# A change to a kernel

A Trainium2 kernel in raw Bass. Each change is traced through the code before it is run; then its result is given, and at the end why.

## The inputs

From the reference program:

~~~python
D_MODEL = 1024
BATCH = 1
SEQ = 256
DEPTH = 2
HEAD_DIM = 64
N_TOK_HEADS = 12
N_KV_HEADS = 3
GQA_GROUP = N_TOK_HEADS // N_KV_HEADS
N_MEM_HEADS = 4
N_MEM = 256
Q_W = N_TOK_HEADS * HEAD_DIM
KV_W = N_KV_HEADS * HEAD_DIM
QM_W = N_MEM_HEADS * HEAD_DIM
IN_W = Q_W + 2 * KV_W + QM_W
MIX_WIDTH = Q_W + QM_W
D_FF = -(-8 * D_MODEL // (3 * 256)) * 256
N_MIXERS = 3
BLOCK = 128
A_RADIUS = 128
C_GROUPS = ((128, 1), (512, 4), (2048, 16))
ROPE_THETA = 500000.0
ROPE_DIMS = HEAD_DIM // 4
AXIAL_THETA = 10000.0
GRID_W = 64
EPS = 1e-6
N_A = (DEPTH + 2) // N_MIXERS
N_B = (DEPTH + 1) // N_MIXERS
ATTN_SCALE = HEAD_DIM ** -0.5
Q_BLOCK = 128
D_FF_2 = 2816
NEG_BIG = -1e30
FORCE_SCORE = 1e9
A_HEADS = 6
A_Q_RANK = 192
A_KV_RANK = 128
A_NOPE = 64
A_ROPE = 32
A_V = 64
B_HEADS = 6
B_KV_GROUPS = 2
B_HPG = B_HEADS // B_KV_GROUPS
B_DH = 64
B_ROT = B_DH // 4
CMP_LEN = 32
CMP_STRIDE = 16
SLC_LEN = 64
SLC_TOPN = 16
WINDOW = 512
C_HEADS = 4
C_DH = 32
C_ROT = C_DH // 4
def setup_inputs(seed=0):
    out = dict(first_inputs(seed))
    for name, value in second_inputs(seed + 1).items():
        if name != "x":
            out[name + "_2"] = value
    return out
def setup_inputs(seed=0):
    import zlib
    import numpy as np
    out = dict(_drawn_inputs(seed))
    spreads = {}
    factors = {'mem_norm_g': 4.317,
     'attn_sink': 8.0,
     'qk_norm_g': 8.0,
     'g_ffn_pre': 2.711,
     'g_ffn_post': 3.699,
     'ffn1_norm_2': 8.0,
     'mix_norm_2': 7.398,
     'mla_q_norm_2': 8.0,
     'mla_kv_norm_2': 8.0,
     'nsa_pe_k_2': 8.0,
     'nsa_pe_v_2': 6.298,
     'nsa_phi_k1_2': 4.716,
     'nsa_phi_k2_2': 4.316,
     'diff_lq1_2': 8.0,
     'diff_lk1_2': 8.0,
     'diff_lq2_2': 8.0,
     'diff_lk2_2': 8.0,
     'diff_sub_norm_2': 55.524,
     'ffn2_norm_2': 8.0,
     'final_norm_2': 8.262}
    for name, (base, spread) in spreads.items():
        noise = np.random.default_rng([zlib.crc32(name.encode()), seed]).standard_normal(out[name].shape)
        drawn = base * np.exp(spread * noise) if base else spread * noise
        out[name] = jnp.asarray(drawn.astype(out[name].dtype))
    for name, factor in factors.items():
        out[name] = (out[name] * factor).astype(out[name].dtype)
    return out
~~~

## The kernel

This version passes the check below. Parts that the changes do not touch are left out, as marked.

~~~python
from contextlib import ExitStack
import concourse.bass as bass
from concourse import mybir
import numpy as np
F32 = mybir.dt.float32
F32R = mybir.dt.float32r
BF16 = mybir.dt.bfloat16
I32 = mybir.dt.int32
ALU = mybir.AluOpType
ACT = mybir.ActivationFunctionType
AX = mybir.AxisListType
P = 128
# ... lines 13 to 42 left out
FULL, CAUSAL, BAND = "full", "causal", "band"
# ... lines 44 to 74 left out
        self.name, self.sem, self.noted, self.n = name, sem, noted, 0
# ... lines 76 to 79 left out
    def at(self, key):
        return self.noted.get((self.name, key), 1)
class Unit:
    def __init__(self, q, k, first, end, value):
        self.q, self.k, self.first, self.end, self.value = q, k, first, end, value
# ... lines 85 to 176 left out
def build(nc, a, noted):
    with ExitStack() as ctx:
# ... lines 179 to 254 left out
        bank = [pair[i // 2][:, 512 * (i % 2):512 * (i % 2 + 1)] for i in range(4)] + [
            ctx.enter_context(nc.psum_tensor(f"bank{i}", [P, 512], F32)) for i in range(4, 8)]
# ... lines 257 to 274 left out
        def columns(w, first):
            return w[:, bass.ds(first, 256)].rearrange("(c p) n -> p c n", p=P)
        def rows(w, first):
            return w[bass.ds(first, 256), :].rearrange("(m p) n -> p m n", p=P)
        def plan_projection(w, parts):
            for first, _ in parts:
                units.append(columns(w, first))
# ... lines 282 to 291 left out
        for l in range(2):
            plan_projection(a["w_mem_kv"][l], ((0, 256), (256, 256)))
            for first, n in GROUPS1:
                for r in range(2):
                    units.append(a["w_in"][l][512 * r:512 * (r + 1), first:first + n]
# ... lines 297 to 340 left out
        rows_ready, turned, turned_hi, turned_lo = (
            sig(n) for n in ("rows_ready", "turned", "turned_hi", "turned_lo"))
# ... lines 343 to 363 left out
        def slot(i, first, last, lo=0, hi=SEQ):
            src, at = slot_home(i)
            return src[first:last, (i - at) * SEQ + lo:(i - at) * SEQ + hi]
# ... lines 367 to 374 left out
        def window_slots(w):
            src, first = slot_home(w.slot)
            at = (w.slot - first) * SEQ
# ... lines 378 to 450 left out
        def _(pool):
# ... lines 452 to 535 left out
            for l in range(2):
                norm(9 + 3 * l)
                if l:
                    pool.wait_ge(turned_lo.sem, turned_lo.at(("o2", 0, 7)))
# ... lines 540 to 587 left out
        def _(act):
# ... lines 589 to 618 left out
            def projection(u0, parts, col0, k0, j, after=None, home=None):
                n = norm_column(j)
                factor = [rstd[:, n + t:n + t + 1] for t in range(NT)]
                for k, (first, new) in enumerate(parts):
# ... lines 623 to 628 left out
                    col = col0 + first + 256 - new
# ... lines 630 to 635 left out
            def first_group(u0, l, g, between=()):
                n = norm_column(1 + 4 * l)
                first, width = GROUPS1[g]
# ... lines 639 to 649 left out
                for t in range(NT):
                    act.activation(proj[:, t, first:first + width], group_bank(g, t)[:, 0:width], ACT.Copy,
# ... lines 652 to 672 left out
            def ffn(f):
# ... lines 674 to 678 left out
                def group(g, p, first=False):
                    if not first:
# ... lines 681 to 945 left out
        def _(dve):
# ... lines 947 to 963 left out
            def turn_lo(name, j, to=xt):
                for p in range(4):
                    dve.wait_ge(turned_hi.sem, turned_hi.at((name, p)))
                    for e in range(2):
                        c = 2 * p + e
                        dve.scalar_tensor_tensor(lo_half(to, c), TURN[p][:, SEQ * e:SEQ * (e + 1)],
                                                 gain_t(j, c), hi_half(to, c).bitcast(F32), ALU.mult,
                                                 ALU.subtract)\
                           .then_inc(turned_lo.sem, turned_lo.mark((name, p)))
# ... lines 973 to 995 left out
            def ffn(f):
# ... lines 997 to 1002 left out
                def gates(g, p, first=False):
                    if not first:
# ... lines 1005 to 1147 left out
            def chunk_lo(key, c, src):
                dve.wait_ge(turned_hi.sem, turned_hi.at(key))
                dve.tensor_tensor(lo_half(xt, c), src[:, 0:SEQ], hi_half(xt, c).bitcast(F32), ALU.subtract)\
                   .then_inc(turned_lo.sem, turned_lo.mark(key))
# ... lines 1152 to 1204 left out
            for l in range(2):
# ... lines 1206 to 1228 left out
                def norm_heads(name, first=0, last=7):
# ... lines 1230 to 1247 left out
                    for i in range(first, last):
# ... lines 1249 to 1342 left out
            for l in range(2):
# ... lines 1344 to 1441 left out
                def compressed_out():
                    dve.wait_ge(small_mm.sem, small_mm.at(("cmp2", l)))
                    k3 = k_cmp[:, :].rearrange("p (i u n) -> p i u n", u=2, n=N_CMP)
                    for u, g, first, count in ((0, 0, 0, 2), (0, 1, 2, 1), (1, 0, 0, 1), (1, 1, 1, 2)):
                        rows_ = slice(HD * u, HD * (u + 1))
                        dve.tensor_copy(k3[rows_, first:first + count, u, :],
# ... lines 1448 to 1546 left out
        def _(pe):
# ... lines 1548 to 1550 left out
            def turn_piece(name, p, src=x, landed=None):
# ... lines 1552 to 1555 left out
                if name == ("mix", 0):
                    pe.wait_ge(turned_lo.sem, turned_lo.at(("mem", p)))
# ... lines 1558 to 1574 left out
                            last = pe.transpose(TURN[p][:, SEQ * e + P * t:SEQ * e + P * (t + 1)],
                                                x[:, t, P * c:P * (c + 1)], ident)
                        if t:
                            last.then_inc(turned.sem, turned.mark((name, p)))
            def turn(name, src=x, landed=None):
                for p in range(4):
                    turn_piece(name, p, src, landed)
            def three(out, hi, lo, w_h, w_l, first, last):
                pe.matmul(out, hi, w_h, start=first, stop=False)
                pe.matmul(out, lo, w_h, start=False, stop=False)
                return pe.matmul(out, hi, w_l, start=False, stop=last)
            def first_unit(out):
                for t in range(NT):
                    o = out[:, 256 * t:256 * (t + 1)]
                    if t == 0:
                        pe.wait_ge(hi_ready, 1)
                    for c in range(KC):
                        if t == 0 and c % 2 == 0:
                            pe.wait_ge(turned_hi.sem, turned_hi.at(("mem", c // 2)))
                        pe.matmul(o, xt_chunk(t, hi_half(memt, c)), w_hi[0][:, 256 * c:256 * (c + 1)],
                                  start=(c == 0), stop=False)
                    for c in range(KC):
                        if t == 0 and c % 2 == 0:
                            pe.wait_ge(turned_lo.sem, turned_lo.at(("mem", c // 2)))
                        pe.matmul(o, xt_chunk(t, lo_half(memt, c)), w_hi[0][:, 256 * c:256 * (c + 1)],
                                  start=False, stop=False)
                    if t == 0:
                        pe.wait_ge(lo_ready, 1)
                    for c in range(KC):
                        last = pe.matmul(o, xt_chunk(t, hi_half(memt, c)), w_lo[0][:, 256 * c:256 * (c + 1)],
                                         start=False, stop=(c == KC - 1))
                last.then_inc(unit_used, 1)
            def projection(u0, n, k0, src=xt, seq=0, pieces=None, before=None, banks=None):
                order = range(KC)
                for k in range(n):
                    s = (u0 + k) % RING
                    if before and k in before:
                        before[k]()
                    if u0 + k == 0:
                        first_unit(ACC[k0 % 4])
                        continue
                    pe.wait_ge(lo_ready, u0 + k + 1)
                    if seq + k >= 4:
                        pe.wait_ge(proj_out.sem, proj_out.at(("unit", u0 + k - 4)))
                    for t in range(NT):
                        for c in order:
                            if pieces and k == 0 and t == 0 and c % 2 == 0:
                                pe.wait_ge(turned_lo.sem, turned_lo.at((pieces, c // 2)))
                            out = (banks or ACC)[(k0 + k) % 4]
                            last = three(out[:, 256 * t:256 * (t + 1)],
                                         xt_chunk(t, hi_half(src, c)), xt_chunk(t, lo_half(src, c)),
                                         w_hi[s][:, 256 * c:256 * (c + 1)], w_lo[s][:, 256 * c:256 * (c + 1)],
                                         c == order[0], c == order[-1])
                    last.then_inc(unit_used, 1)
            def first_projection(u0, pieces, units_, windows):
                for k in units_:
                    s, g, r = (u0 + k) % RING, k // 2, k % 2
                    n = GROUPS1[g][1]
                    if k in windows:
                        windows[k]()
                    pe.wait_ge(lo_ready, u0 + k + 1)
                    if g and r == 0:
                        pe.wait_ge(proj_out.sem, proj_out.at(("unit", u0 + 1 if g == 2 else u0 - 1)))
                    for c in range(4):
                        if g == 0 and c % 2 == 0:
                            pe.wait_ge(turned_lo.sem, turned_lo.at((pieces, 2 * r + c // 2)))
                        for i, (x_part, w_part) in enumerate(((hi_half, w_hi), (lo_half, w_hi), (hi_half, w_lo))):
                            for t in range(NT):
                                last = pe.matmul(group_bank(g, t)[:, 0:n],
                                                 xt_chunk(t, x_part(xt, 4 * r + c)),
                                                 w_part[s][:, n * c:n * (c + 1)],
                                                 start=(r == 0 and c == 0 and i == 0),
                                                 stop=(r == 1 and c == 3 and i == 2))
                    last.then_inc(unit_used, 1)
            def ffn(f, pieces):
                u0 = ffns[f][0]
                base = NG * f
                def wide(u, i, out, first=False):
                    s = u % RING
                    pe.wait_ge(hi_ready, u + 1 + 6 * i)
# ... lines 1655 to 1662 stand in the diff
                    for c in range(KC):
                        for m in range(2):
                            last = pe.matmul(out[:, 512 * m + SEQ:512 * (m + 1)], w[1][:, c, P * m:P * (m + 1)],
                                             hi_half(xt, c), start=False, stop=(c == KC - 1))
                    return last
                def gate_up(u, i, g):
                    pe.wait_ge(gate_summed, base + g)
                    wide(u, i, G_B).then_inc(unit_used, 1)
                    pe.wait_ge(up_summed, base + g)
                    wide(u + 1, i, U_B).then_inc(unit_used, 1)
                def down(u, i, g, p, first, last_group):
                    s = u % RING
                    pe.wait_ge(lo_ready, u + 1 + 6 * i)
                    pe.wait_ge(hidden_lo, base + g + 1)
                    for i1 in range(2):
                        for i2 in range(NT):
                            t, b = (i1, i2) if last_group and f in (0, 1, 5) else (i2, i1)
                            for m in range(2):
                                lo = SEQ * m + P * t
                                last = three(ACC[2 * t + b][:, :], hid_hi[p][:, lo:lo + P],
                                             hid_lo[p][:, lo:lo + P],
                                             w_hi[s][:, D * m + 512 * b:D * m + 512 * (b + 1)],
                                             w_lo[s][:, D * m + 512 * b:D * m + 512 * (b + 1)],
                                             first and m == 0, last_group and m == 1)
                            if last_group and f == 5 and i1 + i2 < 2:
                                last.then_inc(quarter_used, 1)
                        if last_group and f < 5 and i1 == 0:
                            last.then_inc(half_used, 1)
                    last.then_inc(unit_used, 1)
                wide(u0, 0, G_B, True).then_inc(unit_used, 1)
                wide(u0 + 1, 0, U_B).then_inc(unit_used, 1)
                pe.wait_ge(prep_ready.sem, prep_ready.at(("diagonal", f)))
                pe.matmul(ACC[0][:, 0:SEQ], ones[:, :], rstd_diag, start=True, stop=True)\
                  .then_inc(small_mm.sem, small_mm.mark(("rstd rows", f)))
                gate_up(u0 + 2, 0, 1)
                pe.wait_ge(prep_ready.sem, prep_ready.at(("rstd rows", f)))
                down(u0 + 4, 0, 0, 0, True, False)
                with pe.Fori(0, 4) as i:
                    for j in range(2):
                        gate_up(u0 + 5 + 3 * j, i, 2 * i + j + 2)
                        down(u0 + 7 + 3 * j, i, 2 * i + j + 1, 1 - j, False, False)
                gate_up(u0 + 29, 0, 10)
                down(u0 + 31, 0, 9, 1, False, False)
                down(u0 + 32, 0, 10, 0, False, True)
            def bank_free(part, l, task):
                prev = part.before(task)
                if prev is None:
                    return
                if prev[0] == "windows":
                    sgn = heads_out[part.windows[prev[1]].by]
                    pe.wait_ge(sgn.sem, sgn.at((l, part is SECOND, prev[1])))
                elif prev[0] == "back":
                    pe.wait_ge(task_out_a.sem, task_out_a.at((l, *prev)))
                elif prev[0] == "forth":
                    pe.wait_ge(turned_lo.sem, turned_lo.at(("o2", l, prev[1])))
                else:
                    pe.wait_ge(task_out_v.sem, task_out_v.at((l, *prev)))
            def turn_windows(part, l, name, ready=()):
                w = part.windows[name]
                if name not in part.early and name not in part.opening:
                    bank_free(part, l, ("windows", name))
                elif name in part.early and part.early.index(name) >= 4:
                    prev = part.early[part.early.index(name) - 4]
                    sgn = heads_out[part.windows[prev].by]
                    pe.wait_ge(sgn.sem, sgn.at((l, part is SECOND, prev)))
                for sgn, key in ready:
                    pe.wait_ge(sgn.sem, sgn.at(key))
                for m, (src, col) in enumerate(w.sources):
                    for t in range(NT):
                        out = window_bank(part, name)[:, SEQ * m + P * t:SEQ * m + P * (t + 1)]
                        last = pe.transpose(out[0:w.rows, :], token_rows(src, t, col, w.rows), ident)
                last.then_inc(heads_turned.sem, heads_turned.mark((l, part is SECOND, name)))
            def out_half(l, second, u0, k, t):
                s = (u0 + k) % RING
                r, b = OUT_ROWS[second][k // 2], k % 2
                order = [c for c in (ORDER1, ORDER2)[second] if c // 4 == r]
                if t == 0:
                    pe.wait_ge(lo_ready, u0 + k + 1)
                for c in order:
                    if k % 2 == 0 and t == 0:
                        pe.wait_ge(turned_lo.sem, turned_lo.at((OUT[second], l, c)))
# ... lines 1744 to 1751 left out
            def attend(part, l, task_of, ready, last_unit, last_group=None):
                second = part is SECOND
                N = len(part.pairs)
                def scores(n):
# ... lines 1756 to 1768 left out
                    if masks:
                        for t in range(NT):
                            lo, width = scores_at(pr.kind, t)
                            first = 0 if pr.kind == BAND and t else 3 * P - width
                            for u in range(2):
                                pe.matmul(out[:, 512 * u + lo:512 * u + lo + width], ident_b[:, :],
                                          masks_b[:, first:first + width], start=(t == 0), stop=False)
                    for t in range(NT):
                        lo, width = scores_at(pr.kind, t)
                        for u, unit in enumerate(pr.units):
                            last = pe.matmul(out[:, 512 * u + lo:512 * u + lo + width],
                                             slot(unit.q, unit.first, unit.end, P * t, P * (t + 1)),
                                             slot(unit.k, unit.first, unit.end, 0, width),
# ... lines 1782 to 1799 left out
                def values(n):
# ... lines 1801 to 1803 left out
                    if k and (pr.opens or pr.factor and pr.factor[0] == "gate" and pr.factor[2] == 1):
# ... lines 1805 to 1807 left out
                        else:
                            pe.wait_ge(turned_lo.sem, turned_lo.at((OUT[second], l, c)))
# ... lines 1810 to 1819 left out
                    for t in range(NT):
                        first = P * t if pr.kind == CAUSAL else 0
                        for u, unit in enumerate(pr.units):
                            src, col = unit.value
                            last = pe.matmul(o[u][:, first:SEQ], token_rows(src, t, col, HD),
                                             probs_t[n % 2][:, 512 * u + SEQ * t:512 * u + SEQ * (t + 1) - first],
# ... lines 1826 to 1873 left out
            for l in range(2):
                if l == 0:
                    projection(u, 2, 0, memt, pieces="mem",
# ... lines 1877 to 1906 left out
            for l in range(2):
# ... lines 1908 to 2004 left out
                projection(u, 9, 1, pieces=("mix2", l),
# ... lines 2006 to 2045 left out
~~~

## The check

Each version is built for the chip and then run in the instruction-level simulator with its race detector on. The run must end, and the outputs must be finite and agree with the reference within bounds. A version can fail by a data race, a semaphore race, a deadlock, NaN or inf, wrong values, a read of memory that it has not written, or a refusal by the build. The simulator fills memory that was never written with NaN and refuses most reads of bytes that still belong to an earlier tile. The race detector takes semaphore waits and drains, with what follows from them, as order. Queue order serves between TensorE's matmuls and transposes, except in the row-tile case below; on another engine it does not order a compute instruction's write after an earlier compute instruction's read, whatever the distance. It also counts as data races, when nothing orders them, two engines on one PSUM bank and 32-partition quadrant, reads included; two matmuls from different row tiles of one tiling mode into one bank and quadrant; and two Pool instructions in which different Q7 cores both read or both write the same 16 partitions, the cores being counted from each operand's start partition. A wait on an engine's compute instruction covers its earlier compute instructions. Most reads of SBUF or PSUM bytes last written under another tensor's name are refused, padding included.

## Change 1, to the kernel above

~~~diff
--- before.py
+++ after.py
@@ -1655,8 +1655,8 @@
                     w = [v[s][:, :].rearrange("p (c n) -> p c n", c=KC) for v in (w_hi, w_lo)]
                     for j in range(2 * KC):
                         m, c = (j // KC, j % KC) if first else (j % 2, j // 2)
-                        if first and m == 0 and c % 2 == 0:
-                            pe.wait_ge(turned_lo.sem, turned_lo.at((pieces, c // 2)))
+                        if first and m == 0:
+                            pe.wait_ge(turned_lo.sem, turned_lo.at((pieces, c // 2)) - 1 + c % 2)
                         pe.matmul(out[:, 512 * m:512 * (m + 1)], w[0][:, c, P * m:P * (m + 1)],
                                   xt[:, 2 * SEQ * c:2 * SEQ * (c + 1)], start=(c == 0), stop=False)
                     pe.wait_ge(lo_ready, u + 1 + 6 * i)
~~~

### Trace

1. The diff has one hunk, in `wide` of PE's `ffn`. Before, for `first and m == 0`, PE waited at even `c` for `turned_lo.at((pieces, c // 2))`. Now it waits at every `c`, for that value minus 1 at even `c` and for the full value at odd `c`. It touches semaphore `turned_lo`, chunks of `xt`, and the PSUM banks of `out` (`G_B` in the only first call, `wide(u0, 0, G_B, True)`).

2. Counts. `turn_lo` runs `p` 0..3 and `e` 0..1 with `c = 2 * p + e`. Each DVE op does `.then_inc(turned_lo.sem, turned_lo.mark((name, p)))`, so a piece raises the semaphore twice. The body of `mark` is left out; passing waits that need both chunks of a piece imply that `at` gives the second mark. With base V before the turn, piece 0 gives at = V+2. The new waits are c=0: V+1, c=1: V+2, c=2: V+3, c=3: V+4, and so on to c=7: V+8.

3. Are the operands ready? The matmul at c reads `xt[:, 2 * SEQ * c:2 * SEQ * (c + 1)]`, hi and lo halves of chunk c. V+1 comes after `lo_half(to, 0)`. That op followed `dve.wait_ge(turned_hi.sem, turned_hi.at((name, p)))`, so the hi halves of the piece exist too. At c=3, V+4 comes after chunk 3. The last trip, c=7, waits V+8. On the `xt` side each chunk is written before its read. Every printed `turned_lo` increment is on DVE, so nothing suggests ambiguous increments.

4. The old wait may also have freed PSUM. DVE's op reads `TURN[p][:, SEQ * e:SEQ * (e + 1)]`: 256 fp32 columns per `e`, two halves of one 2 KiB bank per piece. Question: where does `G_B` lie relative to `TURN`? The defining lines are left out, so the placement has to come from printed uses.

5. `down` accumulates in `ACC[2 * t + b][:, :]` for four values, each a full 512-column bank, with start only at the first group, while `gate_up` writes `G_B` and `U_B`. These two have 1024 columns each, four banks together. So ACC takes four banks and `G_B` plus `U_B` the other four of eight.

6. Can `TURN` lie in ACC? `first_unit` writes `ACC[0]` (k0 = 0) after waiting only for `hi_ready` and `turned_hi.at(("mem", 0))`, and runs all hi chunks before any `turned_lo` wait, when DVE still has to read the mem pieces in `TURN`. So `ACC[0]` is not a TURN bank. The `f in (0, 1, 5)` order in `down` finishes the t=0 half early, with `half_used` for f < 5. This points to the next norm starting while the t=1 half accumulates in `ACC[2]` and `ACC[3]`, and to the t=0 transposes, which come after those matmuls on PE, starting before these banks are read out, so TURN is likely apart from those as well. The consistent placement is that TURN's four banks are `bank[0:4]`, the halves of the two `pair` tensors, shared with `G_B` and `U_B`.

7. Which TURN bank is the m=0 half of `G_B`? In the kernel before the change, PE first writes it at c=0 after the wait for piece 0 only. If it held piece 1, 2 or 3, that write would race with DVE's later reads. So it is `TURN[0]`. The m-major order `(j // KC, j % KC) if first` fits: the m=1 bank is left alone until all eight chunks are through.

8. Run by hand after the change. DVE finishes p=0, e=0: `turned_lo` = V+1. PE passes its c=0 wait and issues `pe.matmul(out[:, 512 * m:512 * (m + 1)], ..., start=(c == 0), stop=False)`, which writes all 512 columns of `TURN[0]`'s bank. DVE then has still to do p=0, e=1, reading `TURN[0][:, 256:512]`. No wait orders PE's write after that read: the one for V+2 stands before the c=1 matmul, after the write. The old wait for V+2 closed exactly this.

9. The effect is a write over source values that chunk 1's lo half still needs, and a TensorE write beside a VectorE read on one bank and quadrant. The Trainium skill's PSUM page says hardware does not arbitrate this and raises PSUM_COLLISION. Later odd waits add no further PSUM fault: from c=2 on, `TURN[0]` is already read, and `U_B` follows V+8.

10. No increments were removed, and c=7 needs V+8, which DVE reaches without anything that PE issues behind this wait, so no deadlock arises. Wrong values are possible from the same overlap, but the race detector meets the unordered pair first. Forecast: a data race on the PSUM bank shared by `TURN[0]` and `G_B`, with the placement inferred from use rather than printed.

Verdict before the run: it fails with a data race (chance of passing: 10 in 100).

### Result

The version failed with a data race.

~~~text
PsumBankConflict: PSUM bank conflict (core 0): PE WRITE(pair0) and the earlier DVE READ(pair0) both use PSUM bank 0, partitions 0-31, and nothing orders them: the earlier instruction is DVE instruction #144 and engine PE is only synchronized with DVE instructions through #143.
Prior Instruction I-3231 : DVE TensorScalarPtr out=[dt.float32r@xt_60_set+768:[[4096, 128], [1, 256]]] in=[dt.float32@pair0_set+256:[[1024, 128], [1, 256]], dt.float32@gains_t_71_set+25:[[88, 128], [1, 1]], dt.float32@xt_60_set+512:[[4096, 128], [1, 256]]] op0=AluOpType.mult reverse0=False op1=AluOpType.subtract reverse1=False apply_transpose=False is_tensor_scalar_addr=False is_scalar_tensor_tensor=True is_tensor_tensor_scan=False negate_second_output=False  update:S[turned_lo]++1
Current Instruction I-5911 :  PE Matmult wait:S[turned_lo]>=25 out=[dt.float32@pair0_set:[[1024, 128], [1, 512]]] in=[dt.float32r@xt_60_set:[[4096, 128], [1, 512]], dt.float32r@w_hi0_52_set:[[2048, 128], [1, 128]]] start_tensor_calc=True stop_tensor_calc=False tile_size=(128, 128) tile_position=(0, 0) 
~~~

## Trying a fix

Step 8 found this fault. DVE #144 is chunk 1's op: it reads `pair0` from column 256 and writes `xt` from 768. The matmul at c=0, waiting for 25, is ordered only through #143. Only c=0 needs the piece's second mark.

~~~diff
--- before.py
+++ after.py
@@ -1657,5 +1657,6 @@
                         m, c = (j // KC, j % KC) if first else (j % 2, j // 2)
                         if first and m == 0:
-                            pe.wait_ge(turned_lo.sem, turned_lo.at((pieces, c // 2)) - 1 + c % 2)
+                            pe.wait_ge(turned_lo.sem,
+                                       turned_lo.at((pieces, c // 2)) - int(c > 0 and c % 2 == 0))
                         pe.matmul(out[:, 512 * m:512 * (m + 1)], w[0][:, c, P * m:P * (m + 1)],
                                   xt[:, 2 * SEQ * c:2 * SEQ * (c + 1)], start=(c == 0), stop=False)
~~~

At c=0 the wait becomes V+2, so both reads of `TURN[0]` precede the write to its bank. From c=2 on, V+3 to V+8 still admit one chunk at a time; those matmuls write only that bank, and the m=1 half starts after V+8. DVE marks rise in order, so later increments cause no semaphore race. The remaining risk is a left-out reader of the bank or writer of `xt`. Chance of passing: 94 in 100.

The patched version passed the check.

The pass confirms that waiting for V+2 at c=0 closes the fault; the patched version was not run on a chip. The patch cures it, and adds no order beyond the bank's need. It gives up the chunk-0 overlap and keeps the finer waits at 2, 4 and 6. "Only c=0 needs the piece's second mark" is false: odd c need it too, for their operand. No other printed place needs mending.

## Why change 1 failed

The rule that decides is the check's, which also counts two engines on one PSUM bank and quadrant as a race: a write that reuses a bank must be ordered after the last read of it. Before the change, the wait for the whole of piece 0 guarded both the bank's reuse and the `xt` operand.

A chip could be harmed (not run): the Trainium skill's PSUM page says a TensorE write and a VectorE read on one bank and quadrant at the same time raise `PSUM_COLLISION`, and the read mostly gets wrong data. The matmul may also overwrite columns 256 to 511 before DVE reads them.

The trace in hindsight. The forecast was right, and by the real cause; steps 7 and 8 decided it, and they hold. Recounted, V+1 is the message's 25, so V is 24, piece 0 ends at 26 and c=7 waits for 32.

Steps 5 to 7 inferred the placement, since the definitions of `G_B` and `TURN` are left out. The message settles it for `TURN[0]` and the first half of `G_B`: both are bank 0, in `pair0`. The places of the other `TURN` banks stay inferred. Step 2 relied on the left-out body of `mark`; `>=25` with #143 as the last ordered operation agrees with one count per operation. The patched version passed, so no second fault was hidden behind the first.

To carry over. When a wait is split into finer counts, check what else it released besides the operand: here the first matmul with `start` overwrote a PSUM bank whose second half the awaited producer had still to read.
